# Explicit ScalarE/VectorE ordering of weight casts around the two row-normalisation and modulation stages

A Trainium2 kernel in Tile, reviewed for correctness before it was run.

## The reference

~~~python
import jax
import jax.numpy as jnp
from jax import lax
import numpy as np
D_MODEL = 1024
BATCH = 1
SEQ = 256
DEPTH = 1
D_MIX = D_MODEL
D_POOL = D_MIX // 2
D_ATTN = D_MIX - D_POOL
POOL_WINDOWS = (2, 4, 8, 16)
N_POOL_GROUPS = len(POOL_WINDOWS)
POOL_GROUP_DIM = D_POOL // N_POOL_GROUPS
HEAD_DIM = 64
N_HEADS = D_ATTN // HEAD_DIM
DILATION_PAIRS = ((128, 1), (512, 4), (2048, 16))
Q_BLOCK = 128
D_PROJ_IN = D_POOL + 3 * D_ATTN
D_FF = 2816
N_MOD = 9
EPS = 1e-6
kernel_name = "hybrid_pool_dilated_attn_macaron_block"
def rmsnorm(x, g):
    xf = x.astype(jnp.float32)
    y = xf * lax.rsqrt(jnp.mean(xf * xf, axis=-1, keepdims=True) + EPS)
    return (y * g.astype(jnp.float32)).astype(x.dtype)
def modulate(n, shift, scale):
    return n * (1 + scale) + shift
def swiglu(n, w_gate, w_up, w_down):
    return (jax.nn.silu(n @ w_gate) * (n @ w_up)) @ w_down
def alibi_slopes(n_heads):
    return jnp.exp2(-8.0 * jnp.arange(1, n_heads + 1, dtype=jnp.float32) / n_heads)
def multiscale_pool(u, w_pool, pool_scale):
    B, S, C = u.shape
    uf = u.astype(jnp.float32)
    cs0 = jnp.pad(jnp.cumsum(uf, axis=1), ((0, 0), (1, 0), (0, 0)))
    t = jnp.arange(S)
    groups = []
    for g, w in enumerate(POOL_WINDOWS):
        sl = slice(g * POOL_GROUP_DIM, (g + 1) * POOL_GROUP_DIM)
        csg = cs0[..., sl]
        lower = jnp.pad(csg[:, :S + 1 - w], ((0, 0), (w - 1, 0), (0, 0)))
        count = jnp.minimum(t + 1, w).astype(jnp.float32)[None, :, None]
        mean = (csg[:, 1:] - lower) / count
        groups.append(mean - uf[..., sl])
    pooled = jnp.stack(groups, axis=2)
    y = jnp.einsum('bsgc,gcd->bsgd', pooled, w_pool.astype(jnp.float32)).reshape(B, S, C)
    return (y * pool_scale.astype(jnp.float32)).astype(u.dtype)
def dilated_attention(q, k, v):
    B, S, H, Dh = q.shape
    n_blk = S // Q_BLOCK
    slopes = alibi_slopes(H)
    scale = Dh ** -0.5
    def block(i):
        t0 = i * Q_BLOCK
        t = t0 + jnp.arange(Q_BLOCK)
        qb = lax.dynamic_slice_in_dim(q, t0, Q_BLOCK, axis=1).astype(jnp.float32) * scale
        mxs, dens, nums = [], [], []
        for window, dil in DILATION_PAIRS:
            dist = dil * jnp.arange(window // dil + 1)
            idx = t[:, None] - dist[None, :]
            valid = idx >= 0
            idx = jnp.maximum(idx, 0)
            kg = jnp.take(k, idx, axis=1).astype(jnp.float32)
            vg = jnp.take(v, idx, axis=1).astype(jnp.float32)
            s = jnp.einsum('bqhd,bqjhd->bqhj', qb, kg)
            s = s - slopes[:, None] * dist.astype(jnp.float32)[None, :]
            s = jnp.where(valid[None, :, None, :], s, -jnp.inf)
            mx = jnp.max(s, axis=-1)
            p = jnp.exp(s - mx[..., None])
            dens.append(jnp.sum(p, axis=-1))
            nums.append(jnp.einsum('bqhj,bqjhd->bqhd', p, vg))
            mxs.append(mx)
        m_all = jnp.stack(mxs)
        w_r = jnp.exp(m_all - jnp.max(m_all, axis=0))
        num = sum(w_r[r][..., None] * nums[r] for r in range(len(DILATION_PAIRS)))
        den = sum(w_r[r] * dens[r] for r in range(len(DILATION_PAIRS)))
        return (num / den[..., None]).astype(q.dtype)
    out = lax.map(block, jnp.arange(n_blk))
    return jnp.moveaxis(out, 0, 1).reshape(B, S, H, Dh)
def hybrid_mixer(n, w_in, w_pool, pool_scale, w_out):
    B, S, _ = n.shape
    z = n @ w_in
    u, q, k, v = jnp.split(z, [D_POOL, D_POOL + D_ATTN, D_POOL + 2 * D_ATTN], axis=-1)
    y_pool = multiscale_pool(u, w_pool, pool_scale)
    hs = (B, S, N_HEADS, HEAD_DIM)
    y_attn = dilated_attention(q.reshape(hs), k.reshape(hs), v.reshape(hs)).reshape(B, S, D_ATTN)
    return jnp.concatenate([y_pool, y_attn], axis=-1) @ w_out
def setup_inputs(seed: int = 0) -> dict:
    key = jax.random.key(seed)
    ks = jax.random.split(key, 20)
    f32 = jnp.float32
    L, D = DEPTH, D_MODEL
    def nrm(k, shape, fan_in, mult=1.0):
        return jax.random.normal(k, shape, f32) * (mult * fan_in ** -0.5)
    def gain(k, shape):
        return 1.0 + 0.05 * jax.random.normal(k, shape, f32)
    return {
        "x": jax.random.normal(ks[0], (BATCH, SEQ, D), f32),
        "c": jax.random.normal(ks[1], (BATCH, D), f32),
        "w_ada": nrm(ks[2], (L, D, N_MOD * D), D, 0.5),
        "b_ada": 0.02 * jax.random.normal(ks[3], (L, N_MOD * D), f32),
        "g_ffn1": gain(ks[4], (L, D)),
        "w1_gate": nrm(ks[5], (L, D, D_FF), D),
        "w1_up": nrm(ks[6], (L, D, D_FF), D),
        "w1_down": nrm(ks[7], (L, D_FF, D), D_FF),
        "g_mix": gain(ks[8], (L, D)),
        "w_in": nrm(ks[9], (L, D, D_PROJ_IN), D),
        "w_pool": nrm(ks[10], (L, N_POOL_GROUPS, POOL_GROUP_DIM, POOL_GROUP_DIM), POOL_GROUP_DIM),
        "pool_scale": gain(ks[11], (L, D_POOL)),
        "w_out": nrm(ks[12], (L, D_MIX, D), D_MIX),
        "g_ffn2": gain(ks[13], (L, D)),
        "w2_gate": nrm(ks[14], (L, D, D_FF), D),
        "w2_up": nrm(ks[15], (L, D, D_FF), D),
        "w2_down": nrm(ks[16], (L, D_FF, D), D_FF),
        "g_final": gain(ks[17], (D,)),
    }
def reference(x, c, w_ada, b_ada, g_ffn1, w1_gate, w1_up, w1_down, g_mix, w_in, w_pool,
              pool_scale, w_out, g_ffn2, w2_gate, w2_up, w2_down, g_final):
    h = x
    for l in range(DEPTH):
        mod = (jax.nn.silu(c) @ w_ada[l] + b_ada[l])[:, None, :]
        sh1, sc1, gt1, sh2, sc2, gt2, sh3, sc3, gt3 = jnp.split(mod, N_MOD, axis=-1)
        n = modulate(rmsnorm(h, g_ffn1[l]), sh1, sc1)
        h = h + 0.5 * gt1 * swiglu(n, w1_gate[l], w1_up[l], w1_down[l])
        n = modulate(rmsnorm(h, g_mix[l]), sh2, sc2)
        h = h + gt2 * hybrid_mixer(n, w_in[l], w_pool[l], pool_scale[l], w_out[l])
        n = modulate(rmsnorm(h, g_ffn2[l]), sh3, sc3)
        h = h + 0.5 * gt3 * swiglu(n, w2_gate[l], w2_up[l], w2_down[l])
    return rmsnorm(h, g_final)
_drawn_inputs = setup_inputs
def setup_inputs(seed=0):
    import zlib
    import numpy as np
    out = dict(_drawn_inputs(seed))
    spreads = {}
    factors = {'b_ada': 2.884, 'g_ffn1': 7.643, 'g_mix': 5.079, 'pool_scale': 5.448, 'g_ffn2': 7.552}
    for name, (base, spread) in spreads.items():
        noise = np.random.default_rng([zlib.crc32(name.encode()), seed]).standard_normal(out[name].shape)
        drawn = base * np.exp(spread * noise) if base else spread * noise
        out[name] = jnp.asarray(drawn.astype(out[name].dtype))
    for name, factor in factors.items():
        out[name] = (out[name] * factor).astype(out[name].dtype)
    return out
~~~

## The kernel before

This version passed the check below.

~~~python
from contextlib import ExitStack, contextmanager
import numpy as np
import concourse.bass as bass
import concourse.tile as tile
from concourse import mybir
from concourse.bass import ts
from concourse.masks import make_identity
from concourse._compat import with_exitstack
F32 = mybir.dt.float32
F32R = mybir.dt.float32r
AF = mybir.ActivationFunctionType
ALU = mybir.AluOpType
P = 128
S = 256
NT = S // P
D = 1024
KD = D // P
DFF = 2816
NCH = DFF // 256
NMOD = 9
HEADS = 8
DH = 64
WINDOWS = (2, 4, 8, 16)
EPS = 1e-6
SH1, SC1, GT1, SH2, SC2, GT2, SH3, SC3, GT3 = range(NMOD)
LEAD = 4
HOLD = 4
AHEAD = 5
URGENT = 400
TURN = 3
TURN1 = 3
TURN2 = 3
AFTER1 = 3
T2 = 3
WOUT = (2, 0, 1, 3)
ADA = -60
EARLY = 0
FIRST = (0, 1, 4, 5, 2, 3)
WF1 = (1, 22)
WMIX = (0, 8)
WLEAD = (0, 4)
RAW = 4
SPIN = (4, 8, 8, 5)
PARTS = 11
PAD = 336
def lead_set(f, j):
    return (0, 1, 2, 3) if f == 1 or j < KD // 2 else (0, 1, 4, 5)
def plan():
    def pairs(m):
        return [("ada", (m * KD + 2 * i, m * KD + 2 * i + 1)) for i in range(KD // 2)]
    def both(sc, sh):
        return [("ada", (sc * KD + j, sh * KD + j)) for j in range(KD)]
    def ffn(f, first):
        units = []
        for ci in range(first, NCH):
            units += [("gu", (f, ci, 0)), ("gu", (f, ci, 1))]
            if 0 < ci < NCH - HOLD + 1:
                units.append(("down", (f, ci - 1)))
        return units + [("down", (f, ci)) for ci in range(NCH - HOLD, NCH)]
    def weave(main, extra, start, stop):
        out, done = [], 0
        for i, u in enumerate(main):
            out.append(u)
            upto = min(max(i + 1 - start, 0), stop - start) * len(extra) // (stop - start)
            out += extra[done:upto]
            done = max(done, upto)
        return out
    order = []
    first, third = both(SC1, SH1), both(SC3, SH3)
    for j in range(KD):
        if j == KD // 2:
            order += [("gu", (0, ci, 0)) for ci in (4, 5)]
        order += [first[j], ("lead", (0, j))]
    f1 = [("gu", (0, ci, 1)) for ci in (2, 3)] + [("down", (0, ci)) for ci in FIRST[:-1]]
    f1 += [u if u != ("down", (0, 5)) else ("down", (0, FIRST[-1])) for u in ffn(0, 6)]
    order += weave(f1, pairs(GT1) + both(SC2, SH2) + pairs(GT2)[:EARLY], *WF1)
    mix = [("win", (ci, h)) for ci in (1, 2, 3, 0) for h in range(2)] + [("wout", i) for i in WOUT]
    order += weave(mix, pairs(GT2)[EARLY:] + third[:KD // 2], *WMIX)
    order += weave([("lead", (1, j)) for j in range(KD)], third[KD // 2:], *WLEAD)
    f2 = ffn(1, LEAD)
    f2 = f2[:2] + [("down", (1, ci)) for ci in range(LEAD - 1)] + f2[2:]
    order += weave(f2, pairs(GT3), 8, len(f2) - 8)
    return order
def pack(inp):
    def f(name):
        return np.asarray(inp[name])
    adaT = f("w_ada")[0].T.reshape(NMOD * KD, P, D)
    gu, down = [], []
    for i in (1, 2):
        g = f(f"w{i}_gate")[0].reshape(KD, P, NCH, 256)
        u = f(f"w{i}_up")[0].reshape(KD, P, NCH, 256)
        gu.append(np.stack([g, u], axis=3))
        down.append(f(f"w{i}_down")[0].reshape(NCH, 2, P, D))
    win = f("w_in")[0].reshape(2, 4, P, 4, 512)
    wout = f("w_out")[0].reshape(4, 2, P, D)
    order = plan()
    w = np.empty((len(order), P, 2048), np.float32)
    for i, (kind, a) in enumerate(order):
        if kind == "ada":
            w[i].reshape(P, 2, D)[:] = adaT[list(a)].transpose(1, 0, 2)
        elif kind == "lead":
            w[i].reshape(P, LEAD, 2, 256)[:] = gu[a[0]][a[1], :, list(lead_set(*a))].transpose(1, 0, 2, 3)
        elif kind == "gu":
            w[i].reshape(P, 4, 2, 256)[:] = gu[a[0]][4 * a[2]:4 * a[2] + 4, :, a[1]].transpose(1, 0, 2, 3)
        elif kind == "down":
            w[i].reshape(P, 2, D)[:] = down[a[0]][a[1]].transpose(1, 0, 2)
        elif kind == "win":
            w[i].reshape(P, 4, 512)[:] = win[a[1], :, :, a[0]].transpose(1, 0, 2)
        else:
            w[i].reshape(P, 2, D)[:] = wout[a].transpose(1, 0, 2)
    vec = np.concatenate([
        f("b_ada")[0].reshape(NMOD * KD, P).T,
        f("g_ffn1")[0].reshape(KD, P).T,
        f("g_mix")[0].reshape(KD, P).T,
        f("g_ffn2")[0].reshape(KD, P).T,
        f("pool_scale")[0].reshape(4, P).T,
    ], axis=1)
    x = f("x")[0].reshape(NT, P, D).transpose(1, 0, 2).reshape(P, NT * D)
    wpool = f("w_pool")[0].transpose(1, 0, 2).reshape(P, 4 * P)
    return {
        "w": w, "vec": np.ascontiguousarray(vec), "x": np.ascontiguousarray(x),
        "c": np.ascontiguousarray(f("c")), "gf": np.ascontiguousarray(f("g_final")).reshape(1, D),
        "wpool": np.ascontiguousarray(wpool), "band": band(), "bias": bias_table(),
    }
def band():
    t = np.arange(S)
    out = np.zeros((P, 4, 2 * P + 16), np.float32)
    for g, win in enumerate(WINDOWS):
        cnt = np.minimum(t + 1, win).astype(np.float64)
        d = t[None, :] - t[:, None]
        b = np.where((d >= 0) & (d < win), 1.0 / cnt[None, :], 0.0) - (d == 0)
        out[:, g, :P + 16] = b[:P, :P + 16]
        out[:, g, P + 16:] = b[P:, P:]
    return out
def bias_table():
    d = P + np.arange(P)[:, None] - np.arange(S)[None, :]
    cnt = (d <= 128).astype(int) + (d % 4 == 0) + (d % 16 == 0)
    ok = (d >= 0) & (cnt > 0)
    out = np.empty((P, HEADS, S), np.float32)
    for h in range(HEADS):
        slope = 2.0 ** -(8.0 * (h + 1) / HEADS)
        out[:, h] = np.where(ok, slope * d - np.log(np.maximum(cnt, 1)), 1e30)
    return out.reshape(P, HEADS * S)
@with_exitstack
def block_kernel(ctx, tc, w, vec, x, c, gf, wpool, bandd, biasd, out):
    nc = tc.nc
    order = plan()
    const = ctx.enter_context(tc.tile_pool(name="const", bufs=1))
    tiny = ctx.enter_context(tc.tile_pool(name="tiny", bufs=2))
    lay = ctx.enter_context(tc.tile_pool(name="lay", bufs=1))
    rawp = ctx.enter_context(tc.tile_pool(name="rawp", bufs=RAW))
    hip = ctx.enter_context(tc.tile_pool(name="hip", bufs=PARTS))
    lop = ctx.enter_context(tc.tile_pool(name="lop", bufs=PARTS))
    npool = ctx.enter_context(tc.tile_pool(name="npool", bufs=3))
    work = ctx.enter_context(tc.tile_pool(name="work", bufs=2))
    dram = ctx.enter_context(tc.tile_pool(name="dram", bufs=1, space=bass.MemoryType.DRAM))
    accp = ctx.enter_context(tc.tile_pool(name="accp", bufs=4, space=bass.MemoryType.PSUM))
    psp = ctx.enter_context(tc.tile_pool(name="psp", bufs=4, space=bass.MemoryType.PSUM))
    mm = nc.tensor.matmul
    urgent = lambda: tc.high_priority(offset=URGENT)
    ffn1_pool = tc.tile_pool(name="ffn1", bufs=1, reuse_waits="tile")
    fp = [ffn1_pool.__enter__()]
    h = const.tile([P, NT * D], F32, name="h")
    cb = const.tile([P, D], F32, name="cb")
    ident = const.tile([P, P], F32, name="ident")
    lay.tile([P, PAD // 4], F32, name="lay")
    crow = work.tile([P, D], F32, name="crow", tag="gt", bufs=1)[0:1, :]
    vecs = const.tile([P, vec.shape[1]], F32, name="vecs")
    nc.sync.dma_start(h[:, 0:D], x[:, 0:D])
    nc.scalar.dma_start(crow, c)
    nc.sync.dma_start(h[:, D:2 * D], x[:, D:2 * D])
    nc.scalar.dma_start(vecs, vec)
    G1, PS = NMOD * KD, NMOD * KD + 3 * KD
    mod = const.tile([P, NMOD * KD], F32, name="mod")
    acol = const.tile([P, 3 * KD], F32, name="acol")
    make_identity(nc, ident)
    gains = const.tile([P, 3 * KD], F32, name="gains")
    mhalf = const.tile([P, 1], F32, name="mhalf")
    nc.gpsimd.memset(mhalf, -0.5)
    deps = const.tile([P, 1], F32, name="deps")
    nc.gpsimd.memset(deps, D * EPS)
    ones = work.tile([KD, P], F32, name="ones", tag="gs", bufs=1)[0:1, :]
    nc.vector.memset(ones, 1.0)
    pos = [0]
    ready = {}
    bulk = []
    queues = {}
    done_mod = set()
    place = {u: i for i, u in enumerate(order)}
    def order_dep(late, early, reason):
        tc.add_manual_dep(late, early.name, mybir.DependencyInfo(
            mybir.DependencyClass.NoSync, mybir.DependencyReason.DATA), reason=reason)
    @contextmanager
    def in_order():
        traced = nc.cur_bb.bb.instructions
        done, last = len(traced), {}
        yield last
        for i in traced[done:]:
            if i.engine in last:
                order_dep(i, last[i.engine], "in order")
            last[i.engine] = i
    def behind(cast, unit, kind):
        units, first = queues.get(cast.ins.engine, ((1e9, 1e9), None))
        if unit >= units[kind]:
            order_dep(cast.ins, first, "casts later")
    def casts_after(firsts, units):
        for f in firsts:
            queues[f.engine] = (units, f)
        for cast in bulk:
            if any(cast[0].ins.engine == f.engine for f in firsts):
                behind(*cast)
    def note(cast, unit, kind):
        bulk.append((cast, unit, kind))
        behind(cast, unit, kind)
    def fetch():
        i = pos[0]
        pos[0] += 1
        kind, a = order[i]
        raw = rawp.tile([P, 2048], F32, name=f"raw{i}", tag="raw")
        nc.sync.dma_start(raw, w[i])
        if kind == "ada":
            with tc.high_priority(offset=ADA if i >= 2 * KD else 0):
                for s, m in enumerate(a):
                    r = raw[:, ts(s, D)]
                    note(nc.vector.tensor_tensor_reduce(
                        r, r, cb, 1.0, vecs[:, m:m + 1], ALU.mult, ALU.add, mod[:, m:m + 1]), i, 1)
                    done_mod.add(m)
            return
        his, los = [], []
        for s in range(2):
            hi = hip.tile([P, 1024], F32R, name=f"hi{i}_{s}", tag="hi")
            lo = lop.tile([P, 1024], F32R, name=f"lo{i}_{s}", tag="lo")
            n = 1024 // (2 if i in (1, 2 * KD - 1) else 1)
            for o in range(0, 1024, n):
                src = raw[:, s * 1024 + o:s * 1024 + o + n]
                note(nc.scalar.copy(hi[:, o:o + n], src), i + s / 2, 0)
                note(nc.vector.tensor_tensor(lo[:, o:o + n], src, hi[:, o:o + n].bitcast(F32), ALU.subtract), i + s / 2, 0)
            his.append(hi)
            los.append(lo)
        ready[(kind, a)] = (his, los)
    def cols(halves, i):
        return halves[i // 2][:, ts(i % 2, 512)]
    def want(kind, a):
        i = place[(kind, a)]
        n = sum(1 for k, _ in order[i + 1:pos[0]] if k != "ada") if pos[0] > i else -1
        while pos[0] < len(order) and n < AHEAD:
            n += order[pos[0]][0] != "ada"
            fetch()
        return ready[(kind, a)]
    def split(hi_ap, lo_ap, src):
        nc.scalar.copy(hi_ap, src)
        nc.vector.tensor_tensor(lo_ap, src, hi_ap.bitcast(F32), ALU.subtract)
    def turn(src, name):
        pt = psp.tile([P, 4, P], F32, name=name, tag="ps")
        for i in range(4):
            nc.tensor.transpose(pt[:, i, :], src[:, ts(i, P)], ident)
        return pt
    def new_n(tag):
        return (npool.tile([P, KD, P], F32R, name=f"nh{tag}", tag="nh"),
                npool.tile([P, KD, P], F32R, name=f"nl{tag}", tag="nl"))
    def norm_rows(t, tag, accs, g, units):
        ss = None
        for b in range(2):
            tmp = work.tile([P, 512], F32, name=f"res{tag}{b}", tag="t2", bufs=T2)
            nc.vector.tensor_tensor(tmp, accs[b], g[:, ts(b, 512)], ALU.mult)
            hs = h[:, t * D + b * 512:t * D + b * 512 + 512]
            nc.vector.tensor_tensor(hs, hs, tmp, ALU.add)
            v = tiny.tile([P, 1], F32, name=f"v{tag}{b}", tag="v")
            nc.vector.tensor_tensor_reduce(tmp, hs, hs, 1.0, D * EPS if ss is None else ss, ALU.mult, ALU.add, v)
            ss = v
        r = tiny.tile([P, 1], F32, name=f"r{tag}", tag="r")
        nc.gpsimd.tensor_tensor(r, ss, mhalf, ALU.pow)
        xs = [work.tile([P, 512], F32, name=f"xs{tag}{b}", tag="t2", bufs=T2) for b in range(2)]
        rows = [nc.scalar.activation(xs[0], h[:, t * D:t * D + 512], AF.Copy, scale=r),
                nc.vector.tensor_scalar(xs[1], h[:, t * D + 512:t * D + D], r, None, ALU.mult)]
        casts_after([i.ins for i in rows], units)
        return xs
    def norm_mod(xs, which, shm, tag, t=None, xT=None):
        nh, nl = new_n(tag)
        with urgent(), in_order():
            for b in range(2):
                pt = turn(xs[b], f"xt{tag}{b}")
                if xT is not None and b == 1:
                    nc.scalar.copy(xT[:, :, ts(t, P)], pt)
                    continue
                n32 = work.tile([P, 4, P], F32, name=f"n32{tag}{b}", tag="t2", bufs=T2)
                for i in range(4):
                    j = 4 * b + i
                    a, s = acol[:, which * KD + j:which * KD + j + 1], mod[:, shm * KD + j:shm * KD + j + 1]
                    nc.scalar.activation(nh[:, j, :], pt[:, i, :], AF.Identity, bias=s, scale=a)
                    nc.scalar.activation(n32[:, i, :], pt[:, i, :], AF.Identity, bias=s, scale=a)
                    if i % 2:
                        nc.vector.tensor_tensor(nl[:, j - 1:j + 1, :], n32[:, i - 1:i + 1, :],
                                                nh[:, j - 1:j + 1, :].bitcast(F32), ALU.subtract)
        return nh, nl
    def scale_cols(which, scm, lo=0, hi=KD):
        assert all(m * KD + j in done_mod for j in range(lo, hi) for m in (scm, scm - 1))
        nc.vector.scalar_tensor_tensor(
            acol[:, which * KD + lo:which * KD + hi], mod[:, scm * KD + lo:scm * KD + hi], 1.0,
            gains[:, which * KD + lo:which * KD + hi], ALU.add, ALU.mult)
    def gate_rows(gtm, factor):
        assert all(gtm * KD + j in done_mod for j in range(KD))
        pt = psp.tile([KD, P], F32, name=f"gp{gtm}", tag="ps")
        nc.tensor.transpose(pt, mod[:, ts(gtm, KD)], ident)
        sb = work.tile([KD, P], F32, name=f"gs{gtm}", tag="gs", bufs=1)
        nc.scalar.activation(sb, pt, AF.Copy, scale=factor)
        d = dram.tile([KD, P], F32, name=f"gd{gtm}", tag=f"gd{gtm}")
        nc.scalar.dma_start(d, sb)
        g = work.tile([P, D], F32, name=f"gt{gtm}", tag="gt", bufs=1)
        nc.scalar.dma_start(g, d.rearrange("(o a) b -> o (a b)", o=1).to_broadcast([P, D]))
        return g
    def gemm(ps, nh, nl, k, whi, wlo, first, last):
        mm(ps, nh[:, k, :], whi, start=first, stop=False)
        mm(ps, nl[:, k, :], whi, start=False, stop=False)
        mm(ps, nh[:, k, :], wlo, start=False, stop=last)
    def ffn_chunk(f, ci, n, t, between={}):
        ps = psp.tile([P, 512], F32, name=f"gu{f}_{ci}_{t}", tag="ps")
        for hf in range(2):
            hi, lo = want("gu", (f, ci, hf))
            for k in range(4):
                if 4 * hf + k in between:
                    between[4 * hf + k]()
                gemm(ps, n[t][0], n[t][1], 4 * hf + k, cols(hi, k), cols(lo, k),
                     hf == 0 and k == 0, hf == 1 and k == 3)
        return ps
    def swiglu(f, ci, t, ps, pr=None):
        with urgent():
            sg = fp[0].tile([P, 256], F32, name=f"sg{f}_{ci}_{t}", tag="sg", bufs=2)
            nc.scalar.activation(sg, ps[:, 0:256], AF.Silu)
            if pr is None:
                pr = fp[0].tile([P, 256], F32, name=f"pr{f}_{ci}_{t}", tag="pr", bufs=4)
            nc.vector.tensor_tensor(pr, sg, ps[:, 256:512], ALU.mult)
        return pr
    def hidden_t(f, ci, t, pr):
        pt = psp.tile([P, 2, P], F32, name=f"ht{f}_{ci}_{t}", tag="ps")
        for i in range(2):
            nc.tensor.transpose(pt[:, i, :], pr[:, ts(i, P)], ident)
        hh = fp[0].tile([P, 2, P], F32R, name=f"hh{f}_{ci}_{t}", tag="hh", bufs=8)
        hl = fp[0].tile([P, 2, P], F32R, name=f"hl{f}_{ci}_{t}", tag="hl", bufs=8)
        with urgent():
            split(hh, hl, pt)
        return hh, hl
    def down(f, ci, t, hid, accs, banks=(0, 1)):
        hi, lo = want("down", (f, ci))
        hh, hl = hid
        for k in range(2):
            first, last = ci == 0 and k == 0, ci == NCH - 1 and k == 1
            for (a, ww, st, sp) in ((hh, hi, first, False), (hl, hi, False, False), (hh, lo, False, last)):
                for b in banks:
                    mm(accs[b], a[:, k, :], cols(ww, 2 * k + b), start=st, stop=sp)
    def new_acc(tag):
        return [[accp.tile([P, 512], F32, name=f"acc{tag}{t}{b}", tag="acc") for b in range(2)] for t in range(NT)]
    def lead_mod(which, scm, j, src, n):
        want("lead", (which // 2, j))
        with urgent():
            scale_cols(which, scm, j, j + 1)
            a, sh = acol[:, which * KD + j:which * KD + j + 1], mod[:, (scm - 1) * KD + j:(scm - 1) * KD + j + 1]
            n32 = work.tile([P, S], F32, name=f"n32l{which}{j}", tag="t2", bufs=T2)
            for t in range(NT):
                nc.scalar.activation(n[t][0][:, j, :], src[:, ts(t, P)], AF.Identity, bias=sh, scale=a)
            ends = [nc.scalar.activation(n32, src, AF.Identity, bias=sh, scale=a)]
            for t in range(NT):
                ends.append(nc.vector.tensor_tensor(n[t][1][:, j, :], n32[:, ts(t, P)], n[t][0][:, j, :].bitcast(F32),
                                                    ALU.subtract))
            if which == 0:
                u = place["lead", (0, j)]
                casts_after([i.ins for i in ends], (u + 0.5, u + 1))
    def lead_step(f, j, n, items, banks, tt=range(NT)):
        hi, lo = want("lead", (f, j))
        passes = ((0, hi), (1, hi), (0, lo))
        end = KD - 1 if f == 1 else KD // 2 - 1
        if j % (end + 1) < end:
            steps = [(p, ci, t) for p in range(3) for ci in items for t in tt]
        else:
            steps = [(p, ci, t) for ci in items for t in tt for p in range(3)]
        for p, ci, t in steps:
            a, ww = passes[p]
            last = j == KD - 1 or (ci, j) in ((2, end), (3, end))
            mm(banks[ci][t], n[t][a][:, j, :], cols(ww, lead_set(f, j).index(ci)), start=j == 0 and p == 0,
               stop=last and p == 2)
    def lead_out(f, banks, chunks):
        prl = [fp[0].tile([P, 4, 256], F32, name=f"prl{f}{b}", tag="prl", bufs=2) for b in range(2)]
        return {ci: [swiglu(f, ci, t, banks[ci][t], prl[i // 2][:, 2 * (i % 2) + t, :]) for t in range(NT)]
                for i, ci in enumerate(chunks)}
    def ffn_rest(f, ci0, n, prev, pci, accs, finish, gate):
        hid = {}
        for ci in range(ci0, NCH):
            ps0 = ffn_chunk(f, ci, n, 0)
            pr0 = swiglu(f, ci, 0, ps0)
            hid[pci] = [hidden_t(f, pci, t, prev[t]) for t in range(NT)]
            ps1 = ffn_chunk(f, ci, n, 1)
            pr1 = swiglu(f, ci, 1, ps1)
            if pci < NCH - HOLD:
                for t in range(NT):
                    down(f, pci, t, hid[pci][t], accs[t])
            prev, pci = [pr0, pr1], ci
            if ci == NCH - 2:
                gate()
        last = range(NCH - HOLD, NCH)
        for ci in last[:-1]:
            down(f, ci, 0, hid[ci][0], accs[0])
        hid[NCH - 1] = [hidden_t(f, NCH - 1, t, prev[t]) for t in range(NT)]
        down(f, NCH - 1, 0, hid[NCH - 1][0], accs[0])
        after = finish(0)
        for banks in ((0, 1),) if f == 0 else ((0,), (1,)):
            for ci in last:
                if after and ci == last[TURN]:
                    after()
                down(f, ci, 1, hid[ci][1], accs[1], banks)
    spin_ps = accp.tile([P, 2 * P], F32, name="spin", tag="acc")
    spin_in = ident.bitcast(mybir.dt.bfloat16)
    def spin(n):
        for _ in range(n):
            mm(spin_ps, spin_in[:, 0:P], spin_in, start=True, stop=True)
    def x_rows(t, b):
        return nc.scalar.activation(xs[t][:, ts(b, 512)], h[:, t * D + b * 512:t * D + b * 512 + 512], AF.Copy, scale=rs[t])
    def x_keep(t, b, pt):
        nc.scalar.copy(xT[b][:, :, ts(t, P)], pt)
    raw = [rawp.tile([P, 2048], F32, name=f"raw{i}", tag="raw") for i in range(2)]
    for r, ww in zip(raw, (w[0], w[1])):
        for s in range(2):
            nc.sync.dma_start(r[:, ts(s, D)], ww[:, ts(s, D)])
    pos[0] = 2
    his = [hip.tile([P, 1024], F32R, name=f"hi1_{s}", tag="hi") for s in range(2)]
    los = [lop.tile([P, 1024], F32R, name=f"lo1_{s}", tag="lo") for s in range(2)]
    ready[order[1]] = (his, los)
    xT = [fp[0].tile([P, 4, S], F32, name=f"xT{b}", tag="prl", bufs=2) for b in range(2)]
    xs, rs, turned = [], [], []
    n1 = [new_n(f"a{t}") for t in range(NT)]
    with in_order() as last:
        spin(SPIN[0])
        for b in range(2):
            pc = psp.tile([P, 512], F32, name=f"pc{b}", tag="ps")
            mm(pc, ones, crow[:, ts(b, 512)], start=True, stop=True)
            nc.scalar.activation(cb[:, ts(b, 512)], pc, AF.Silu)
        for t in range(NT):
            spin(SPIN[1 + t])
            xs.append(hip.tile([P, D], F32, name=f"xs{t}", tag="hi"))
            v = tiny.tile([P, 1], F32, name=f"vx{t}", tag="v")
            ht = h[:, ts(t, D)]
            nc.vector.tensor_tensor_reduce(xs[t], ht, ht, 1.0, D * EPS, ALU.mult, ALU.add, v)
            rs.append(tiny.tile([P, 1], F32, name=f"rx{t}", tag="r"))
            nc.gpsimd.tensor_tensor(rs[t], v, mhalf, ALU.pow)
            x_rows(t, 0)
            turned.append(turn(xs[t][:, 0:512], f"xt{t}0"))
        spin(SPIN[3])
        nc.vector.tensor_scalar(gains, vecs[:, G1:PS], float(D) ** 0.5, None, ALU.mult)
        for s, m in enumerate(order[0][1]):
            r = raw[0][:, ts(s, D)]
            nc.vector.tensor_tensor_reduce(r, r, cb, 1.0, vecs[:, m:m + 1], ALU.mult, ALU.add, mod[:, m:m + 1])
            done_mod.add(m)
        scale_cols(0, SC1, 0, 1)
        a, sh = acol[:, 0:1], mod[:, SH1 * KD:SH1 * KD + 1]
        n32 = work.tile([P, S], F32, name="n32l00", tag="t2", bufs=T2)
        for q in range(4):
            src = raw[1][:, ts(q, 512)]
            hi, lo = his[q // 2][:, ts(q % 2, 512)], los[q // 2][:, ts(q % 2, 512)]
            if q == 0:
                nc.vector.tensor_copy(hi, src)
                for t in range(NT):
                    nc.scalar.activation(n1[t][0][:, 0, :], turned[t][:, 0, :], AF.Identity, bias=sh, scale=a)
                    nc.vector.tensor_scalar(n32[:, ts(t, P)], turned[t][:, 0, :], a, sh, ALU.mult, ALU.add)
                for t in range(NT):
                    nc.vector.tensor_tensor(n1[t][1][:, 0, :], n32[:, ts(t, P)], n1[t][0][:, 0, :].bitcast(F32),
                                            ALU.subtract)
            else:
                nc.scalar.copy(hi, src)
                if q < 3:
                    x_keep(q - 1, 0, turned[q - 1])
            nc.vector.tensor_tensor(lo, src, hi.bitcast(F32), ALU.subtract)
    casts_after([last[e] for e in last if e in (nc.scalar.engine, nc.vector.engine)], (2, 2))
    nm = {}
    lead = {ci: [(psp if ci > 1 else accp).tile([P, 512], F32, name=f"ld{t}{ci}", tag="ps" if ci > 1 else "acc")
                 for t in range(NT)] for ci in range(LEAD)}
    for j in range(KD // 2):
        if j:
            lead_mod(0, SC1, j, xT[0][:, j, :], n1)
        lead_step(0, j, n1, (2, 3, 0, 1) if j else range(LEAD), lead)
        if j == 1:
            for t in range(NT):
                note(x_rows(t, 1), 4, 0)
    part = {}
    for ci in (2, 3):
        for t in range(NT):
            part[ci, t] = fp[0].tile([P, 512], F32, name=f"part{ci}{t}", tag="part", bufs=4)
            with urgent():
                nc.scalar.copy(part[ci, t], lead[ci][t])
    for ci in (4, 5):
        x_keep(ci - 4, 1, turn(xs[ci - 4][:, 512:D], f"xt{ci - 4}1"))
        lead[ci] = [psp.tile([P, 512], F32, name=f"ld{t}{ci}", tag="ps") for t in range(NT)]
        hi, lo = want("gu", (0, ci, 0))
        for t in range(NT):
            for k in range(KD // 2):
                gemm(lead[ci][t], n1[t][0], n1[t][1], k, cols(hi, k), cols(lo, k), k == 0, False)
    for j in range(KD // 2, KD):
        lead_mod(0, SC1, j, xT[1][:, j - KD // 2, :], n1)
        lead_step(0, j, n1, (4, 5, 0, 1), lead)
    prs = lead_out(0, lead, (4, 5, 0, 1))
    def second_half(ci, t):
        ps = psp.tile([P, 512], F32, name=f"sh{t}{ci}", tag="ps")
        hi, lo = want("gu", (0, ci, 1))
        for k in range(KD // 2):
            gemm(ps, n1[t][0], n1[t][1], KD // 2 + k, cols(hi, k), cols(lo, k), k == 0, k == KD // 2 - 1)
        pt = part[ci, t]
        with urgent():
            nc.vector.tensor_tensor(pt, pt, ps, ALU.add)
        return swiglu(0, ci, t, pt, pt[:, 0:256])
    def hids(ci):
        return [hidden_t(0, ci, t, prs[ci][t]) for t in range(NT)]
    def both_down(ci, hid):
        for t in range(NT):
            down(0, ci, t, hid[t], nm["acc"][t])
    def finish1(t):
        with urgent():
            if t == 0:
                scale_cols(1, SC2)
            xs = norm_rows(t, f"b{t}", nm["acc"][t], nm["g"],
                           (place["win", (1, 1)] + 0.5 if t == 0 else place["win", (3, 0)], place["win", (1, 0)]))
        return lambda: nm.update({t: norm_mod(xs, 1, SH2, f"b{t}")})
    prs[2] = [second_half(2, t) for t in range(NT)]
    h0 = hids(0)
    prs[3] = [second_half(3, 0)]
    h1 = hids(1)
    prs[3].append(second_half(3, 1))
    nm["acc"] = new_acc("f0")
    both_down(0, h0)
    h4 = hids(4)
    both_down(1, h1)
    h5 = hids(5)
    both_down(4, h4)
    h2 = hids(2)
    both_down(5, h5)
    both_down(2, h2)
    ffn_rest(0, 6, n1, prs[3], 3, nm["acc"], finish1, lambda: nm.update(g=gate_rows(GT1, 0.5)))
    ffn1_pool.__exit__(None, None, None)
    mix_pool = tc.tile_pool(name="mix", bufs=1, reuse_waits="tile")
    xp = mix_pool.__enter__()
    def zchunk(ci, t, scale=1.0, between={}):
        ps = accp.tile([P, 512], F32, name=f"zp{ci}{t}", tag="acc")
        for hf in range(2):
            hi, lo = want("win", (ci, hf))
            for k in range(4):
                if 4 * hf + k in between:
                    between[4 * hf + k]()
                gemm(ps, nm[t][0], nm[t][1], 4 * hf + k, cols(hi, k), cols(lo, k),
                     hf == 0 and k == 0, hf == 1 and k == 3)
        z = xp.tile([P, 512], F32, name=f"z{ci}{t}", tag="z", bufs=4)
        with urgent():
            nc.scalar.activation(z, ps, AF.Copy, scale=scale)
        return z
    qT = xp.tile([P, 4, S], F32, name="qT")
    kT = xp.tile([P, 4, S], F32, name="kT")
    probs = {}
    def scores(hd):
        hp, o = hd // 2, (hd % 2) * DH
        ps = psp.tile([P, 384], F32, name=f"sc{hd}", tag="ps")
        mm(ps[:, 0:P], qT[o:o + DH, hp, 0:P], kT[o:o + DH, hp, 0:P], start=True, stop=True)
        mm(ps[:, P:3 * P], qT[o:o + DH, hp, P:S], kT[o:o + DH, hp, :], start=True, stop=True)
        with urgent():
            if hd % 2 == 0:
                scores.bias = xp.tile([P, 2 * S], F32, name=f"bias{hd}", tag="bias", bufs=4)
                nc.scalar.dma_start(scores.bias, biasd[:, hd * S:hd * S + 2 * S])
            bias = scores.bias[:, ts(hd % 2, S)]
            p = xp.tile([P, 384], F32, name=f"p{hd}", tag="p", bufs=3)
            mx = tiny.tile([P, 2], F32, name=f"mx{hd}", tag="mx", bufs=4)
            den = tiny.tile([P, 2], F32, name=f"den{hd}", tag="den", bufs=4)
            rec = tiny.tile([P, 2], F32, name=f"rec{hd}", tag="rec", bufs=4)
            for t, sl in ((0, slice(0, P)), (1, slice(P, 3 * P))):
                nc.vector.tensor_tensor_reduce(p[:, sl], ps[:, sl], bias[:, P:S] if t == 0 else bias, 1.0, 3e38,
                                               ALU.add, ALU.min, mx[:, t:t + 1])
                nc.scalar.activation(p[:, sl], p[:, sl], AF.Exp, bias=mx[:, t:t + 1], scale=-1.0,
                                     accum_out=den[:, t:t + 1])
            nc.vector.reciprocal(rec, den)
            for t, sl in ((0, slice(0, P)), (1, slice(P, 3 * P))):
                nc.vector.tensor_scalar(p[:, sl], p[:, sl], rec[:, t:t + 1], None, ALU.mult)
        probs[hd] = p
    def heads_out(hp, v, y):
        pts = []
        for hd in (2 * hp, 2 * hp + 1):
            pt = psp.tile([P, 3, P], F32, name=f"pt{hd}", tag="ps")
            for i in range(3):
                nc.tensor.transpose(pt[:, i, :], probs[hd][:, ts(i, P)], ident)
            sb = xp.tile([P, 384], F32, name=f"pts{hd}", tag="pts", bufs=2)
            with urgent():
                nc.scalar.copy(sb, pt.rearrange("p a b -> p (a b)"))
            pts.append(sb)
        ps = psp.tile([P, S], F32, name=f"yt{hp}", tag="ps")
        for e in range(2):
            hd = 2 * hp + e
            o = slice(e * DH, e * DH + DH)
            mm(ps[o, :], v[0][:, ts(hd, DH)], pts[e][:, 0:S], start=True, stop=False)
            mm(ps[o, P:S], v[1][:, ts(hd, DH)], pts[e][:, S:384], start=False, stop=True)
        with urgent():
            for t in range(NT):
                split(y[t][0][:, 4 + hp, :], y[t][1][:, 4 + hp, :], ps[:, ts(t, P)])
    def pool_group(g, u, y):
        bands = xp.tile([P, 2 * P + 16], F32, name=f"bands{g}", tag="bands", bufs=4)
        nc.scalar.dma_start(bands, bandd[:, g])
        wp = xp.tile([P, P], F32, name=f"wp{g}", tag="wp", bufs=4)
        nc.scalar.dma_start(wp, wpool[:, ts(g, P)])
        ps = psp.tile([P, S], F32, name=f"po{g}", tag="ps")
        mm(ps[:, 0:P], u[0][:, ts(g, P)], bands[:, 0:P], start=True, stop=True)
        mm(ps[:, P:S], u[1][:, ts(g, P)], bands[:, P + 16:], start=True, stop=False)
        mm(ps[:, P:P + 16], u[0][:, ts(g, P)], bands[:, P:P + 16], start=False, stop=True)
        pl = xp.tile([P, S], F32, name=f"pl{g}", tag="pl", bufs=1)
        with urgent():
            nc.scalar.copy(pl, ps)
        p2 = psp.tile([P, S], F32, name=f"pw{g}", tag="ps")
        mm(p2, wp, pl, start=True, stop=True)
        with urgent():
            sc = vecs[:, PS + g:PS + g + 1]
            for t in range(NT):
                yh, yl = y[t]
                nc.scalar.activation(yh[:, g, :], p2[:, ts(t, P)], AF.Copy, scale=sc)
                nc.vector.scalar_tensor_tensor(yl[:, g, :], p2[:, ts(t, P)], sc, yh[:, g, :].bitcast(F32),
                                               ALU.mult, ALU.subtract)
    after = finish1(1)
    QS = -DH ** -0.5
    y = [new_n(f"y{t}") for t in range(NT)]
    z = {}
    def turn_heads(name, dst, t):
        def go():
            pt = turn(z[name], f"t{name}")
            with urgent():
                nc.scalar.copy(dst[:, :, ts(t, P)], pt)
        return go
    z["q0"] = zchunk(1, 0, QS)
    z["k0"] = zchunk(2, 0, 1.0, {AFTER1: after, 5: turn_heads("q0", qT, 0)})
    z["q1"] = zchunk(1, 1, QS, {3: turn_heads("k0", kT, 0)})
    z["k1"] = zchunk(2, 1, 1.0, {3: turn_heads("q1", qT, 1)})
    sc = [lambda hd=hd: scores(hd) for hd in range(HEADS)]
    ho = [lambda hp=hp: heads_out(hp, (z["v0"], z["v1"]), y) for hp in range(HEADS // 2)]
    z["v0"] = zchunk(3, 0, 1.0, {3: turn_heads("k1", kT, 1), 6: sc[0], 7: sc[1]})
    z["v1"] = zchunk(3, 1, 1.0, {1: sc[2]})
    z["u0"] = zchunk(0, 0, 1.0, {1: ho[0], 3: sc[3], 4: sc[4], 7: ho[1]})
    sc[5]()
    z["u1"] = zchunk(0, 1, 1.0, {1: sc[6], 3: ho[2], 4: sc[7], 6: lambda: nm.update(g2=gate_rows(GT2, 1.0))})
    for g in range(4):
        pool_group(g, (z["u0"], z["u1"]), y)
    ho[3]()
    mix_pool.__exit__(None, None, None)
    ffn2_pool = tc.tile_pool(name="ffn2", bufs=1, reuse_waits="tile")
    fp[0] = ffn2_pool.__enter__()
    acc2 = new_acc("m")
    xT3 = fp[0].tile([P, 4, S], F32, name="xT3", tag="prl", bufs=2)
    def wout(t, banks, after=None):
        for n, i in enumerate(WOUT):
            if after and n == TURN1:
                after()
            hi, lo = want("wout", i)
            yh, yl = y[t]
            for kk in range(2):
                k = 2 * i + kk
                for (a, ww, st, sp) in ((yh, hi, n + kk == 0, False), (yl, hi, False, False),
                                        (yh, lo, False, n == 3 and kk == 1)):
                    for b in banks:
                        mm(acc2[t][b], a[:, k, :], cols(ww, 2 * kk + b), start=st, stop=sp)
    n3 = {}
    def finish2(t):
        with urgent():
            if t == 0:
                scale_cols(2, SC3, 0, KD // 2)
            xs = norm_rows(t, f"c{t}", acc2[t], nm["g2"],
                           (place["lead", (1, 1)] + 0.5, place["lead", (1, 2)]) if t == 0 else
                           (place["lead", (1, 3)], place["lead", (1, 2)]))
        return lambda: n3.update({t: norm_mod(xs, 2, SH3, f"c{t}", t, xT3)})
    wout(0, (0, 1))
    after = finish2(0)
    wout(1, (0, 1), after)
    after = finish2(1)
    lead = [[None] * NT for ci in range(LEAD)]
    for t in range(NT):
        for ci in range(LEAD):
            lead[ci][t] = (psp if ci > 1 else accp).tile([P, 512], F32, name=f"le{t}{ci}", tag="ps" if ci > 1 else "acc")
        for j in range(KD // 2):
            if t == 0 and j == TURN2:
                after()
            lead_step(1, j, n3, range(LEAD), lead, (t,))
    for j in range(KD // 2, KD):
        lead_mod(2, SC3, j, xT3[:, j - KD // 2, :], n3)
        lead_step(1, j, n3, (2, 3, 0, 1), lead)
    gfb = fp[0].tile([P, D], F32, name="gfb")
    nc.scalar.dma_start(gfb, gf.to_broadcast([P, D]))
    nc.scalar.mul(gfb, gfb, float(D) ** 0.5)
    def finish3(t):
        with urgent():
            o = fp[0].tile([P, D], F32, name=f"o{t}", tag="prl", bufs=2)
            ss = tiny.tile([P, 4], F32, name=f"sso{t}", tag="sso", bufs=1)
            ht, g = h[:, ts(t, D)], nm["g3"]
            for part in (((0, 512),), ((512, 768), (768, D))):
                acc_b = nm["acc"][t][part[0][0] // 512]
                for a, b in part:
                    nc.vector.tensor_tensor(o[:, a:b], acc_b[:, a % 512:(b - 1) % 512 + 1], g[:, a:b], ALU.mult)
                for a, b in part:
                    nc.vector.tensor_tensor(ht[:, a:b], ht[:, a:b], o[:, a:b], ALU.add)
                for a, b in part:
                    sq = work.tile([P, 512], F32, name=f"sqo{t}{a}", tag="t2", bufs=T2)
                    n = (0, 512, 768).index(a)
                    nc.scalar.activation(sq[:, 0:b - a], ht[:, a:b], AF.Square, accum_out=ss[:, n:n + 1])
                    if n == 0:
                        nc.gpsimd.tensor_tensor(ss[:, 0:1], ss[:, 0:1], deps, ALU.add)
                for a, b in part:
                    nc.vector.tensor_tensor(o[:, a:b], ht[:, a:b], gfb[:, a:b], ALU.mult)
            v = tiny.tile([P, 1], F32, name=f"vo{t}", tag="v")
            nc.vector.tensor_scalar(v, ss[:, 1:2], ss[:, 2:3], ss[:, 0:1], ALU.add, ALU.add)
            r = tiny.tile([P, 1], F32, name=f"ro{t}", tag="r")
            nc.gpsimd.tensor_tensor(r, v, mhalf, ALU.pow)
            for a, b in ((0, 320), (320, 640)):
                nc.vector.tensor_scalar(o[:, a:b], o[:, a:b], r, None, ALU.mult)
                nc.sync.dma_start(out[t * P:(t + 1) * P, a:b], o[:, a:b])
            nc.scalar.activation(o[:, 640:D], o[:, 640:D], AF.Copy, scale=r)
            nc.scalar.dma_start(out[t * P:(t + 1) * P, 640:D], o[:, 640:D])
    prs = lead_out(1, lead, (2, 3, 0, 1))
    ps0 = ffn_chunk(1, LEAD, n3, 0)
    pr0 = swiglu(1, LEAD, 0, ps0)
    hid = [[hidden_t(1, ci, t, prs[ci][t]) for t in range(NT)] for ci in range(2)]
    ps1 = ffn_chunk(1, LEAD, n3, 1)
    pr1 = swiglu(1, LEAD, 1, ps1)
    nm["acc"] = new_acc("f1")
    for ci in range(LEAD):
        if ci > 1:
            hid.append([hidden_t(1, ci, t, prs[ci][t]) for t in range(NT)])
        for t in range(NT):
            down(1, ci, t, hid[ci][t], nm["acc"][t])
    ffn_rest(1, LEAD + 1, n3, [pr0, pr1], LEAD, nm["acc"], finish3, lambda: nm.update(g3=gate_rows(GT3, 0.5)))
    finish3(1)
    ffn2_pool.__exit__(None, None, None)
_INS = ["w", "vec", "x", "c", "gf", "wpool", "band", "bias"]
_OUTS = [((S, D), "float32")]
def kernel(**inputs):
    import concourse.bacc as _bacc
    from concourse.bass_utils import run_bass_kernel_spmd as _run
    packed = pack(inputs)
    nc = _bacc.Bacc("TRN2", target_bir_lowering=False, num_devices=1)
    arrays, args = {}, []
    for name in _INS:
        a = np.ascontiguousarray(packed[name])
        arrays[f"in_{name}_dram"] = a
        args.append(nc.dram_tensor(f"in_{name}_dram", a.shape, mybir.dt.from_np(a.dtype), kind="ExternalInput").ap())
    for i, (shape, dtype) in enumerate(_OUTS):
        dt = mybir.dt.from_np(np.dtype(dtype))
        args.append(nc.dram_tensor(f"out_{i}_dram", shape, dt, kind="ExternalOutput").ap())
    with tile.TileContext(nc) as tc:
        block_kernel(tc, *args)
    r = _run(nc, [arrays], core_ids=[0])
    return np.asarray(r.results[0]["out_0_dram"]).reshape(1, S, D)
~~~

## The change

The change fixes the order in which ScalarE and VectorE interleave the weight hi/lo casts with the row scaling and modulation before the mixer and before the second FFN. It remembers each unit's cast instructions, the row-scaling instructions and the first and last modulation instruction per engine. It then chains them with NoSync edges: token-block 0 rows, the next casts, block 0 modulation, the later casts, then block 1. One further edge keeps the first deferred adaLN reduction behind the last of these casts, so that the critical chain is served first.

~~~diff
--- before.py
+++ after.py
@@ -184,8 +184,9 @@
     pos = [0]
     ready = {}
     bulk = []
     queues = {}
+    casts = {}
     done_mod = set()
     place = {u: i for i, u in enumerate(order)}
     def order_dep(late, early, reason):
         tc.add_manual_dep(late, early.name, mybir.DependencyInfo(
@@ -196,10 +197,15 @@
         done, last = len(traced), {}
         yield last
         for i in traced[done:]:
             if i.engine in last:
-                order_dep(i, last[i.engine], "in order")
-            last[i.engine] = i
+                order_dep(i, last[i.engine][1], "in order")
+            last[i.engine] = (last.get(i.engine, (i,))[0], i)
+    def line_up(*groups):
+        for (_, early), (late, _) in zip(groups, groups[1:]):
+            order_dep(late, early, "line up")
+    def halves_of(units, e):
+        return [(casts[u, s][e],) * 2 for u in units for s in range(2)]
     def behind(cast, unit, kind):
         units, first = queues.get(cast.ins.engine, ((1e9, 1e9), None))
         if unit >= units[kind]:
             order_dep(cast.ins, first, "casts later")
@@ -234,8 +240,9 @@
             for o in range(0, 1024, n):
                 src = raw[:, s * 1024 + o:s * 1024 + o + n]
                 note(nc.scalar.copy(hi[:, o:o + n], src), i + s / 2, 0)
                 note(nc.vector.tensor_tensor(lo[:, o:o + n], src, hi[:, o:o + n].bitcast(F32), ALU.subtract), i + s / 2, 0)
+                casts[order[i], s] = bulk[-2][0].ins, bulk[-1][0].ins
             his.append(hi)
             los.append(lo)
         ready[(kind, a)] = (his, los)
     def cols(halves, i):
@@ -257,8 +264,9 @@
         return pt
     def new_n(tag):
         return (npool.tile([P, KD, P], F32R, name=f"nh{tag}", tag="nh"),
                 npool.tile([P, KD, P], F32R, name=f"nl{tag}", tag="nl"))
+    chain = {}
     def norm_rows(t, tag, accs, g, units):
         ss = None
         for b in range(2):
             tmp = work.tile([P, 512], F32, name=f"res{tag}{b}", tag="t2", bufs=T2)
@@ -273,12 +281,13 @@
         xs = [work.tile([P, 512], F32, name=f"xs{tag}{b}", tag="t2", bufs=T2) for b in range(2)]
         rows = [nc.scalar.activation(xs[0], h[:, t * D:t * D + 512], AF.Copy, scale=r),
                 nc.vector.tensor_scalar(xs[1], h[:, t * D + 512:t * D + D], r, None, ALU.mult)]
         casts_after([i.ins for i in rows], units)
+        chain[tag, "rows"] = [(i.ins, i.ins) for i in rows]
         return xs
     def norm_mod(xs, which, shm, tag, t=None, xT=None):
         nh, nl = new_n(tag)
-        with urgent(), in_order():
+        with urgent(), in_order() as last:
             for b in range(2):
                 pt = turn(xs[b], f"xt{tag}{b}")
                 if xT is not None and b == 1:
                     nc.scalar.copy(xT[:, :, ts(t, P)], pt)
@@ -291,8 +300,9 @@
                     nc.scalar.activation(n32[:, i, :], pt[:, i, :], AF.Identity, bias=s, scale=a)
                     if i % 2:
                         nc.vector.tensor_tensor(nl[:, j - 1:j + 1, :], n32[:, i - 1:i + 1, :],
                                                 nh[:, j - 1:j + 1, :].bitcast(F32), ALU.subtract)
+        chain[tag, "mod"] = [last[nc.scalar.engine], last[nc.vector.engine]]
         return nh, nl
     def scale_cols(which, scm, lo=0, hi=KD):
         assert all(m * KD + j in done_mod for j in range(lo, hi) for m in (scm, scm - 1))
         nc.vector.scalar_tensor_tensor(
@@ -467,9 +477,9 @@
                 nc.scalar.copy(hi, src)
                 if q < 3:
                     x_keep(q - 1, 0, turned[q - 1])
             nc.vector.tensor_tensor(lo, src, hi.bitcast(F32), ALU.subtract)
-    casts_after([last[e] for e in last if e in (nc.scalar.engine, nc.vector.engine)], (2, 2))
+    casts_after([last[e][1] for e in last if e in (nc.scalar.engine, nc.vector.engine)], (2, 2))
     nm = {}
     lead = {ci: [(psp if ci > 1 else accp).tile([P, 512], F32, name=f"ld{t}{ci}", tag="ps" if ci > 1 else "acc")
                  for t in range(NT)] for ci in range(LEAD)}
     for j in range(KD // 2):
@@ -515,9 +525,19 @@
             if t == 0:
                 scale_cols(1, SC2)
             xs = norm_rows(t, f"b{t}", nm["acc"][t], nm["g"],
                            (place["win", (1, 1)] + 0.5 if t == 0 else place["win", (3, 0)], place["win", (1, 0)]))
-        return lambda: nm.update({t: norm_mod(xs, 1, SH2, f"b{t}")})
+        def after():
+            nm[t] = norm_mod(xs, 1, SH2, f"b{t}")
+            if t == 1:
+                r0, m0, r1, m1 = [chain[f"b{u}", kind] for u in range(NT) for kind in ("rows", "mod")]
+                soon = [halves_of([("win", (1, 1)), ("win", (2, 0))], e)[1:] for e in range(2)]
+                late = [halves_of([("win", (2, 1))], e) for e in range(2)]
+                line_up(r0[0], *soon[0], m0[0], *late[0], r1[0], m1[0])
+                line_up(r0[1], *soon[1], m0[1])
+                line_up(r1[1], *late[1], m1[1])
+                line_up(late[1][-1], *[(c.ins, c.ins) for c, i, kind in bulk if kind and i > place["win", (1, 0)]][:1])
+        return after
     prs[2] = [second_half(2, t) for t in range(NT)]
     h0 = hids(0)
     prs[3] = [second_half(3, 0)]
     h1 = hids(1)
@@ -662,9 +682,18 @@
                 scale_cols(2, SC3, 0, KD // 2)
             xs = norm_rows(t, f"c{t}", acc2[t], nm["g2"],
                            (place["lead", (1, 1)] + 0.5, place["lead", (1, 2)]) if t == 0 else
                            (place["lead", (1, 3)], place["lead", (1, 2)]))
-        return lambda: n3.update({t: norm_mod(xs, 2, SH3, f"c{t}", t, xT3)})
+        def after():
+            n3[t] = norm_mod(xs, 2, SH3, f"c{t}", t, xT3)
+            if t == 1:
+                r0, m0, r1, m1 = [chain[f"c{u}", kind] for u in range(NT) for kind in ("rows", "mod")]
+                soon = [halves_of([("lead", (1, 1)), ("lead", (1, 2))], e)[1:] for e in range(2)]
+                late = [halves_of([("lead", (1, 3))], e) for e in range(2)]
+                line_up(r0[0], *soon[0], m0[0], *late[0], r1[0], m1[0])
+                line_up(r0[1], *soon[1], m0[1])
+                line_up(r1[1], *late[1], m1[1])
+        return after
     wout(0, (0, 1))
     after = finish2(0)
     wout(1, (0, 1), after)
     after = finish2(1)
~~~

## The check

The check is the build for the chip, then a run in the instruction-level simulator with its race detector on. The run must end, and the outputs must be finite and agree with the reference within bounds. The ways it can end:

A. it passes
B. a data race: two accesses to the same memory (SBUF, PSUM or DRAM) that nothing orders, a PSUM bank conflict among them
C. a semaphore race: a wait that different increments can meet, or an increment or clear that is not ordered with a wait and can change what the wait sees
D. deadlock or hang: instructions wait on each other for ever, whether the build finds the cycle, the simulator stops, or the run times out
E. NaN or inf turns up in an output or on the way
F. wrong values: finite, but they differ from the reference by more than the check allows
G. a read of memory that was never written or still holds another tile's data, or an access out of bounds
H. the build refuses the kernel: no space, an operand or instruction that the hardware rules do not allow, or a check of the builder such as low-precision accumulation
I. the chip stops the program with an error

## The review, before the run

The change adds no data movement, tile, semaphore or arithmetic. It can break through a Python fault, an edge across engines, or a cycle made of new edges plus slot limits.

**Bookkeeping.** `last` now holds (first, last) per engine. Both old uses are updated: `last[i.engine][1]` in `in_order` and `last[e][1]` in the startup `casts_after`. `chain[tag, "mod"]` is read after the `with` block exits, so `last` is filled. For tag c with `b == 1` only a scalar copy is emitted, but `b == 0` supplies VectorE entries. `bulk[-2]` and `bulk[-1]` are the ScalarE and VectorE casts just noted.

**Keys exist when read.** The mixer `after` runs at k=3 of `zchunk(2, 0)`. By then `want("win", (2, 0))` has fetched five further non-ada units, so win(2,1) is present. The FFN2 `after` runs at j=3, and `want("wout", 3)` alone already reached lead(1,4). Block 0's chain entries are written earlier.

**Engines.** Index 0 is always ScalarE and index 1 VectorE in `rows`, `mod`, `soon` and `late`. The last mixer edge joins a VectorE lo cast to a VectorE reduction. Every NoSync edge is therefore on one queue. None joins two instructions with a direct data dependence. The edge from `r0` to `soon[...][0]` only repeats one that `casts_after` made.

**hi/lo slots, 11 each, mixer.** Downs 7–10 hold 8, win(1,0) takes 2 and win(1,1)s0 takes the eleventh.
- `soon` is win(1,1)s1, win(2,0)s0 and win(2,0)s1. These need down 7 s0, down 7 s1 and down 8 s0 freed by the t=1 pass.
- `late` is win(2,1)s0 and s1. These need down 8 s1 and down 9 s0.
- The t=1 downs wait for neither block 0's modulation nor the casts after it, so there is no cycle.

**raw slots, 4: the least trusted place.** The stream is win(1,0), A0, win(1,1), A1, win(2,0), A2, win(2,1), A3. The second `casts_after` puts all A reductions behind block 1's VectorE row, `r1[1]`. The t2 first-write order puts `r1[1]` behind `r1[0]`, which now waits for the hi casts of win(2,1).
- So A0, A1 and A2 are all unread when win(2,1) must load. They hold three slots and win(2,1) takes the fourth.
- That fits exactly, because win(1,0), win(1,1) and win(2,0) are all cast before block 0's modulation. One more unit in `late` would deadlock.
- It relies on slots coming from a free pool. Strict rotation would make A2 wait on A0 and close a loop.
- The extra edge from the last lo cast of win(2,1) to A0 is consistent: that cast needs `r1[1]`, its own raw data, the hi cast of its half, the lo cast before it and a free lo slot.

**t2, three slots.** Block 1's residual tiles follow both n32 tiles of block 0, whose modulation now waits for `soon`. `soon` needs only block 0's rows and downs 7 and 8 at t=1. Block 1's rows need the t=1 accumulators, which do not depend on `late`.

**FFN2.** The geometry repeats. Four wout units hold 8 slots. `soon` waits for the first two wout units of t=1 and `late` for the second and third, while block 1's rows need all four. The ada units after lead(1,0) and lead(1,1) are not behind these rows. Only the one after lead(1,2) is held, so raw has slack.

**PSUM.** Block 1's turned tiles are released by its modulation, which needs casts but no new PSUM slot. The t=1 lead banks still follow them. Accumulator banks and start/stop flags are unchanged.

**Races, numerics, reads.** Tile derives semaphores from the accesses, which are the same. Values and shapes are unchanged, so there is no new uninitialised read.

Every new edge fits one topological order: r0, soon, m0, late hi, r1, late lo, m1 and the deferred reductions. The remaining doubt is the exact fit in raw.

A 86%, B 1%, C 1%, D 9%, E 0.5%, F 1%, G 0.5%, H 1%, I 0%.

Forecast: A

## The result

The version deadlocked.

~~~text
DeadlockException: Deadlock detected!
Tile raw82_2752 (needed by I-2753, InstDMACopy from kernel.py::226) is waiting for a slot of tag 'raw' of pool 'rawp' (bufs=4); all of that tag's slots are held by raw78_2591, raw79_2595, raw80_2617, raw81_2621.
If the tiles on a line above must be live at the same time, raise bufs= for their tag or give some of them another tag.
  line 772, in kernel: with tile.TileContext(nc) as tc:
~~~

## The repair

A later version passed the same check. Against the failing version:

~~~diff
--- before.py
+++ after.py
@@ -37,7 +37,7 @@
 EARLY = 0
 FIRST = (0, 1, 4, 5, 2, 3)
 WF1 = (1, 22)
-WMIX = (0, 8)
+WMIX = (4, 12)
 WLEAD = (0, 4)
 RAW = 4
 SPIN = (4, 8, 8, 5)
@@ -525,7 +525,7 @@
             if t == 0:
                 scale_cols(1, SC2)
             xs = norm_rows(t, f"b{t}", nm["acc"][t], nm["g"],
-                           (place["win", (1, 1)] + 0.5 if t == 0 else place["win", (3, 0)], place["win", (1, 0)]))
+                           (place["win", (1, 1)] + 0.5 if t == 0 else place["win", (3, 0)], place["win", (1, 0)] + 1))
         def after():
             nm[t] = norm_mod(xs, 1, SH2, f"b{t}")
             if t == 1:
@@ -535,7 +535,6 @@
                 line_up(r0[0], *soon[0], m0[0], *late[0], r1[0], m1[0])
                 line_up(r0[1], *soon[1], m0[1])
                 line_up(r1[1], *late[1], m1[1])
-                line_up(late[1][-1], *[(c.ins, c.ins) for c, i, kind in bulk if kind and i > place["win", (1, 0)]][:1])
         return after
     prs[2] = [second_half(2, t) for t in range(NT)]
     h0 = hids(0)
@@ -682,7 +681,7 @@
                 scale_cols(2, SC3, 0, KD // 2)
             xs = norm_rows(t, f"c{t}", acc2[t], nm["g2"],
                            (place["lead", (1, 1)] + 0.5, place["lead", (1, 2)]) if t == 0 else
-                           (place["lead", (1, 3)], place["lead", (1, 2)]))
+                           (place["lead", (1, 4)], place["lead", (1, 2)]))
         def after():
             n3[t] = norm_mod(xs, 2, SH3, f"c{t}", t, xT3)
             if t == 1:
~~~

## Which parts matter

Each of these was run through the same check:

- only the part of the repair at lines 40 to 40 (from `WMIX = (0, 8)`) of the failing version: deadlocked, as before
- only the part of the repair at lines 528 to 528 (from `(place["win", (1, 1)] + 0.5 if t == 0 else place["win", (3, 0)], place`) of the failing version: deadlocked, as before
- only the part of the repair at lines 538 to 538 (from `line_up(late[1][-1], *[(c.ins, c.ins) for c, i, kind in bulk if kind a`) of the failing version: deadlocked, as before
- only the part of the repair at lines 685 to 685 (from `(place["lead", (1, 3)], place["lead", (1, 2)]))`) of the failing version: passed the check

## Why

The fault is a contradiction between two orderings of the same ScalarE instructions in the second-FFN stage. It is a cycle of two instructions, and the full slots are its symptom.

**First ordering, old line.** For t = 1, `finish2` passes `(place["lead", (1, 3)], place["lead", (1, 2)])` to `norm_rows`, which hands it to `casts_after`. `behind` adds an edge whenever `unit >= units[kind]`. Every cast of unit lead(1,3) or later is therefore placed behind block 1's row scaling on its engine. On ScalarE that row is `r1[0]`.

**Second ordering, new lines.** `late` is `halves_of([("lead", (1, 3))], e)`. `line_up(r0[0], *soon[0], m0[0], *late[0], r1[0], m1[0])` puts `r1[0]` behind the hi casts of lead(1,3).

In code order, the casts of lead(1,3) are traced during `wout(0, (0, 1))`, because `want` fetches until five non-ada units lie ahead. The row `r1[0]` is traced later, in `finish2(1)`, and `casts_after` then makes the earlier-traced casts wait for it. Later still, at `j == TURN2`, `line_up` makes `r1[0]` wait for those casts. Neither can go first.

**Arithmetic of the message.** The first block of `plan()` gives 18 units (0–17). The first-FFN weave gives 23 + 12 = 35 (18–52). The mixer gives 12 + 8 = 20 (53–72). The leads of the second FFN follow:
- lead(1,0) is 73, lead(1,1) is 75 and lead(1,2) is 77, with ada units at 74, 76 and 78.
- lead(1,3) is 79, the last of these ada units is 80, lead(1,4) is 81 and lead(1,5) is 82.

The four holders, all earlier in the stream than the waiter raw82, are each stuck on block 1's rows:
- raw79 needs its hi casts, which are in the cycle.
- raw81 is cast behind the rows, since 81 >= 79.
- raw78 and raw80 are reduced behind `r1[1]`, since both are >= 77.

`r1[1]` cannot start either. Its `t2` tile is first written after the one `r1[0]` writes. So raw82 finds no slot.

**Repair.** At line 685, `place["lead", (1, 3)]` becomes `place["lead", (1, 4)]`, so the threshold is 81. Unit 79 is then no longer sent behind `r1[0]`. Its hi casts run between block 0's modulation and block 1's rows, and `line_up(r1[1], *late[1], m1[1])` still orders its lo casts. This removes the cycle, so it is a cure. The runs of parts decide it: this line alone passed.

The other three parts each left the deadlock when applied alone, and the passing run did without them. `WMIX`, the `+ 1` at line 528 and the removed edge at line 538 concern the mixer's reductions. The mixer never had the contradiction. Its threshold is win(3,0) = 61, the next cast unit past its `late` unit win(2,1) = 59 (unit 60 is an ada unit).

More `bufs` for `raw`, as the message suggests, would leave the two-instruction cycle in place (not run). What those three parts bring, in speed for instance, the evidence does not show.

## On a chip

No program would reach a chip, because the build raises `DeadlockException` on leaving `tile.TileContext(nc)`. This is a real contradiction and more than a checker's objection: by the code, no order of the ScalarE queue satisfies both edges.

## The review in hindsight

The review missed the fault at "**FFN2.** The geometry repeats." It assumed that the thresholds passed to `norm_rows` stand in the same relation to `late` in both stages. In the mixer the t = 1 threshold is `place["win", (3, 0)]`, the next cast unit after `late`'s win(2,1). In the second FFN it is `place["lead", (1, 3)]`, the very unit in `late`, and `behind` tests with `>=`. Setting those two lines side by side shows the cycle before any run.

The same gap is in the closing claim, "Every new edge fits one topological order: r0, soon, m0, late hi, r1". That order is built from the new edges. The older `casts_after` edge from `r1` back to late hi is missing from it for tag c.

"Only the one after lead(1,2) is held, so raw has slack" also fails. The ada unit after lead(1,3) is held too, and both appear in the message as raw78 and raw80.

The review's finding that the mixer's raw slots fit exactly is consistent with the runs, since the mixer was left unchanged in the version that passed with line 685 alone. Its least trusted place was in the wrong stage.

## What to carry to other kernels

When a change adds explicit ordering edges beside an existing rule that also adds edges, list for each instruction what both say, and look for a pair ordered in both directions before counting slots. Compare every threshold with its inclusive or exclusive test against the exact units in the new chain. When the same pattern is written twice, redo the index arithmetic for each copy. A message that all slots of a tag are held can be the symptom of an ordering cycle, so ask why each holder cannot finish before raising `bufs`.
